# A change to a kernel

A Trainium2 kernel in raw Bass. Each change is traced through the code before it is run; then its result is given, and at the end why.

## The inputs

From the reference program:

~~~python
D_MODEL = 1024
BATCH = 1
SEQ = 512
DEPTH = 2
N_MIXERS = 2
N_RET_LAYERS = (DEPTH + 1) // 2
N_GDN_LAYERS = DEPTH // 2
RET_HEADS = 4
RET_QK_DIM = D_MODEL // RET_HEADS
RET_V_DIM = 2 * D_MODEL // RET_HEADS
RET_QK_W = RET_HEADS * RET_QK_DIM
RET_V_W = RET_HEADS * RET_V_DIM
RET_IN_W = 2 * RET_QK_W + 2 * RET_V_W
RET_CHUNK = 128
ROPE_BASE = 10000.0
GDN_HEADS = 8
GDN_K_DIM = D_MODEL // GDN_HEADS
GDN_V_DIM = D_MODEL // GDN_HEADS
GDN_QK_W = GDN_HEADS * GDN_K_DIM
GDN_V_W = GDN_HEADS * GDN_V_DIM
GDN_CONV_CH = 2 * GDN_QK_W + GDN_V_W
GDN_IN_W = GDN_CONV_CH + GDN_V_W + 2 * GDN_HEADS
GDN_CHUNK = 64
CONV_WIDTH = 4
D_FF = 4 * D_MODEL
EPS = 1e-6
kernel_name = "hybrid_retention_gated_deltanet_trunk"
_drawn_inputs = setup_inputs
def setup_inputs(seed: int = 0) -> dict:
    key = jax.random.key(seed)
    ks = jax.random.split(key, 16)
    nr, nd = N_RET_LAYERS, N_GDN_LAYERS
    nrm = jax.random.normal
    x = nrm(ks[0], (BATCH, SEQ, D_MODEL), jnp.float32)
    norm_gains = 1.0 + 0.02 * nrm(ks[1], (DEPTH, 4, D_MODEL), jnp.float32)
    ret_w_in = nrm(ks[2], (nr, D_MODEL, RET_IN_W), jnp.float32) * D_MODEL ** -0.5
    ret_gn_gain = 1.0 + 0.02 * nrm(ks[3], (nr, RET_V_W), jnp.float32)
    ret_w_out = nrm(ks[4], (nr, RET_V_W, D_MODEL), jnp.float32) * RET_V_W ** -0.5
    gdn_w_in = nrm(ks[5], (nd, D_MODEL, GDN_IN_W), jnp.float32) * D_MODEL ** -0.5
    gdn_conv_w = nrm(ks[6], (nd, CONV_WIDTH, GDN_CONV_CH), jnp.float32) * CONV_WIDTH ** -0.5
    gdn_a_log = jnp.log(jax.random.uniform(ks[7], (nd, GDN_HEADS), jnp.float32, 1.0, 16.0))
    dt = jnp.exp(jax.random.uniform(ks[8], (nd, GDN_HEADS), jnp.float32,
                                    float(np.log(1e-3)), float(np.log(1e-1))))
    gdn_dt_bias = dt + jnp.log(-jnp.expm1(-dt))
    gdn_norm_gain = 1.0 + 0.02 * nrm(ks[9], (nd, GDN_V_DIM), jnp.float32)
    gdn_w_out = nrm(ks[10], (nd, GDN_V_W, D_MODEL), jnp.float32) * GDN_V_W ** -0.5
    mlp_w_up = nrm(ks[11], (DEPTH, D_MODEL, D_FF), jnp.float32) * D_MODEL ** -0.5
    mlp_w_down = nrm(ks[12], (DEPTH, D_FF, D_MODEL), jnp.float32) * D_FF ** -0.5
    return {"x": x, "norm_gains": norm_gains,
            "ret_w_in": ret_w_in, "ret_gn_gain": ret_gn_gain, "ret_w_out": ret_w_out,
            "gdn_w_in": gdn_w_in, "gdn_conv_w": gdn_conv_w, "gdn_a_log": gdn_a_log,
            "gdn_dt_bias": gdn_dt_bias, "gdn_norm_gain": gdn_norm_gain, "gdn_w_out": gdn_w_out,
            "mlp_w_up": mlp_w_up, "mlp_w_down": mlp_w_down}
def setup_inputs(seed=0):
    import zlib
    import numpy as np
    out = dict(_drawn_inputs(seed))
    spreads = {}
    factors = {}
    for name, (base, spread) in spreads.items():
        noise = np.random.default_rng([zlib.crc32(name.encode()), seed]).standard_normal(out[name].shape)
        drawn = base * np.exp(spread * noise) if base else spread * noise
        out[name] = __import__('jax').numpy.asarray(drawn.astype(out[name].dtype))
    for name, factor in factors.items():
        out[name] = (out[name] * factor).astype(out[name].dtype)
    return out
~~~

## The kernel

This version passes the check below. Parts that the changes do not touch are left out, as marked.

~~~python
from contextlib import ExitStack
import numpy as np
import concourse.bass as bass
from concourse import mybir
F32 = mybir.dt.float32
F32R = mybir.dt.float32r
U8 = mybir.dt.uint8
BF16 = mybir.dt.bfloat16
ALU = mybir.AluOpType
ACT = mybir.ActivationFunctionType
AX = mybir.AxisListType
P = 128
D = 1024
T = 512
KT = D // P
TT = T // P
# ... lines 17 to 26 left out
GC = 512
# ... lines 28 to 55 left out
def hybrid_trunk(nc, x, norm_gains, ret_w_in, ret_gn_gain, ret_w_out, gdn_w_in, gdn_conv_w, gdn_a_log,
# ... lines 57 to 66 left out
    resid = plan.tile("resid", [P, TT, D], F32)
# ... lines 68 to 70 left out
    w_raw = plan.tile("w_raw", [P, 2, CK, GC], F32)
    w_hi = plan.tile("w_hi", [P, 2, CK, GC], F32R)
    w_lo = plan.tile("w_lo", [P, 2, CK, GC], F32R)
    gains_at = plan.place(8 * KB)
    gains = plan.tile("gains", [P, 2, D], F32, gains_at)
    SS_MIX, ROOT_MIX, SS_RES, ROOT_RES, NEWTON, RSTD_MIX, RSTD_RES, EPS_COL, SS_HALF, HALF_EPS = \
        0, 1, 2, 3, 4, 7, 8, 9, 10, 11
    eps = stat[:, EPS_COL, 0:1]
    big_at = plan.place(0)
    def big(name, shape, dtype, kb):
        made = plan.tile(name, shape, dtype, big_at + int(kb * KB))
        size = int(np.prod(shape[1:])) * {U8: 1, BF16: 2}.get(dtype, 4)
        assert big_at + int(kb * KB) + size <= nc.sbuf_usable_end
        return made
    normed = big("normed", [P, 2, D], F32, 64)
    mix = big("mix", [P, TT, D], F32, 80)
    warm = big("warm", [P, P + T], BF16, 0)
    raw_side = [big(f"raw_side{n}", [P, CK, GC], F32, 80 + 8 * n) for n in range(2)]
    RAW = [w_raw[:, 0, :, :], w_raw[:, 1, :, :]] + [t[:, :, :] for t in raw_side]
    qk_t = big("qk_t", [P, 2 * KT, T], F32, 0)
    v_tm = big("v_tm", [P, TT, 2 * D], F32, 32)
    gate = big("gate", [P, TT, 2 * D], F32, 64)
    rope_tmp = big("rope_tmp", [P, 4, T], F32, 64)
    rope = big("rope", [P, 2, T], F32, 72)
    score = plan.tile("score", [P, 2, TT, T], F32, act_at)
    decay = plan.tile("decay", [P, RH, T], F32, act_at + 16 * KB)
    bn = plan.tile("bn", [P, RH * TT, 16], F32, act_at + 24 * KB)
    centred = plan.tile("centred", [P, 3, RV], F32, act_at + 26 * KB)
    BN_MEAN, BN_VAR, BN_ROOT, BN_NEWTON, BN_RSTD = 6, 7, 8, 9, 12
    y_hi = big("y_hi", [P, VT, T], F32R, 0)
    y_lo = big("y_lo", [P, VT, T], F32R, 32)
    hid_hi = big("hid_hi", [P, HALF_TILES, T], F32R, 0)
    hid_lo = big("hid_lo", [P, HALF_TILES, T], F32R, 32)
    relu = big("relu", [P, 4, T], F32, 64)
    side_hi = [big(f"side_hi{n}", [P, CK, GC], F32R, 8 * n) for n in range(4)]
    side_lo = [big(f"side_lo{n}", [P, CK, GC], F32R, 32 + 8 * n) for n in range(4)]
# ... lines 107 to 112 stand in the diff
    gv = big("gv", [P, GH, T], F32, 16)
    gq = big("gq", [P, GH, T], F32, 32)
    gz = big("gz", [P, 2, TT, GC], F32, 48)
    neg_l_t = big("neg_l_t", [P, UNITS, P], F32, 64)
    k_tok = [plan.tile("k_tok0", [P, UNITS // 2, P], F32, gains_at), big("k_tok1", [P, UNITS // 2, P], F32, 64)]
    x_in = big("x_in", [P, GH, P], F32, 72)
    o_in = big("o_in", [P, GH, P], F32, 76)
    block_l = big("block_l", [P, BLOCK, BLOCK], F32, 56)
    block_tmp = big("block_tmp", [P, BLOCK, BLOCK], F32, 60)
    attn = big("attn", [P, UNITS, P], F32, 80)
    go_hi = big("go_hi", [P, KT, T], F32R, 0)
    go_lo = big("go_lo", [P, KT, T], F32R, 32)
    ba_hi = big("ba_hi", [P, KT, P], F32R, 32)
    ba_lo = big("ba_lo", [P, KT, P], F32R, 36)
    ba_t = big("ba_t", [P, T], F32, 56)
    ba_cols = big("ba_cols", [P, TT, 2 * GH], F32, 58)
    conv_rows = big("conv_rows", [CONV * 3 * KT, P], F32, 59)
    ba_raw = big("ba_raw", [P, KT, 2 * GH], F32, 96.25)
    col = big("col", [P, 13, UNITS], F32, 96.25)
    (BETA, G, NEG_GCUM, EXP_G, EXP_TOT, EXP_REST, SS_K, SS_Q, R_K, N_K, R_Q, S_U, S_V) = range(13)
    EXP_G_Q = SS_Q
    z_gain = big("z_gain", [P, P], F32, 97.875)
    conv_w = big("conv_w", [P, CONV, 3 * KT], F32, 98.875)
    head_rows = big("head_rows", [P, 4, GH], F32, 99.25)
    g_rows = big("g_rows", [UNITS, P], F32, 62)
    g_spread = nc.dram_tensor("g_spread", (UNITS, P), F32, kind="Internal").ap()
    ct = plan.tile("ct", [P, 16, UNITS], F32, dump_at)
    inv_t = plan.tile("inv_t", [P, UNITS, P], F32, act_at)
    upright = plan.tile("upright", [P, UNITS, BLOCK], F32, act_at + 16 * KB)
    half_prod = plan.tile("half_prod", [P, UNITS, BLOCK], F32, act_at + 20 * KB)
    pair = [plan.tile(f"pair{n}", [P, UNITS // 2, 2 * BLOCK], F32, act_at + (24 + 4 * n) * KB) for n in range(2)]
    states = [plan.tile(f"state{n}", [P, GH, P], F32, act_at + (16 + 12 * n) * KB) for n in range(2)]
    o_sq = plan.tile("o_sq", [P, GH, P], F32, act_at + 20 * KB)
    v_new = plan.tile("v_new", [P, GH, P], F32, act_at + 24 * KB)
# ... lines 147 to 168 left out
    with ExitStack() as ctx:
        bank = [ctx.enter_context(nc.psum_tensor(f"bank{n}", [P, T], F32)) for n in range(8)]
        sems = {}
        def sem(name):
            if name not in sems:
                sems[name] = ctx.enter_context(nc.semaphore(name))
            return sems[name]
# ... lines 176 to 209 left out
        def _(sp):
            def stream(start, groups, w, chunks, col0=0):
# ... lines 212 to 218 left out
                if c0 == 0:
                    sp.dma_start(resid[:, 0, :], x[0, 0:P, :]).then_inc(sem("x_landed0"), 16)
                    sp.dma_start(gains[:, 1, :], norm_gains[0, 0, :].partition_broadcast(P))\
                        .then_inc(sem("gains_landed"), 16)
                    load(0, 0, slice(col0, col0 + GC))
                    load(0, 1, slice(col0, col0 + GC))
                    for m in (2, 3):
                        sp.dma_start(resid[:, m, :], x[0, m * P:(m + 1) * P, :]).then_inc(sem(f"x_landed{m}"), 16)
                    for j in range(2):
                        sp.dma_start(raw_side[j][:, :, :], rows[:, j * CK:(j + 1) * CK, GC:2 * GC])\
                            .then_inc(sem(f"side_landed{j}"), 16)
                    sp.wait_ge(sem("dve_low"), 1)
                with sp.Fori(0 if c0 else 2, groups) as g:
                    cols = bass.ds(sp.snap(g * GC + col0), GC)
# ... lines 233 to 236 left out
                    stream(up, 4, mlp_w_up[layer], 2, half * FF // 2)
                    stream(down, 2, mlp_w_down[layer, half * FF // 2:(half + 1) * FF // 2, :], 4)
            stream(RET_QK, 12, ret_w_in[0], 2)
            stream(RET_OUT, 2, ret_w_out[0], 4)
            sp.dma_start(ba_raw[:, :, :], gdn_w_in[0].rearrange("(k p) n -> p k n", p=P)[:, :, 4 * D:GDN_IN])\
                .then_inc(sem("ba_landed"), 16)
            stream_mlp(0)
            for start, first in ((GDN_K, D), (GDN_V, 2 * D), (GDN_Q, 0), (GDN_Z, 3 * D)):
                stream(start, 2, gdn_w_in[0], 2, first)
            stream(GDN_OUT, 2, gdn_w_out[0], 2)
            stream_mlp(1)
            for m in range(TT):
                sp.wait_ge(sem("residual_low"), m + 1)
                sp.dma_start(out[0, m * P:(m + 1) * P, 0:GC], resid[:, m, 0:GC]).then_inc(sem("stored"), 16)
                sp.wait_ge(sem("residual_done"), 3 * TT + m + 1)
                sp.dma_start(out[0, m * P:(m + 1) * P, GC:D], resid[:, m, GC:D]).then_inc(sem("stored"), 16)
            sp.wait_ge(sem("stored"), 16 * 2 * TT)
        @block.gpsimd
        def _(pool):
            def low_part(raw, before, slot, pieces=1):
                for half in range(2):
                    pool.wait_ge(w_high, before + (half + 1))
                    for n in range(pieces):
                        k = half * CK // 2 + n
                        kt = slice(k, k + CK // 2 // pieces)
                        done = nc.gpsimd.tensor_tensor(LO[slot][:, kt, :], RAW[raw][:, kt, :],
                                                       HI[slot][:, kt, :].bitcast(F32), ALU.subtract)
                    done.then_inc(w_ready, 1)
            def low_parts(first, last):
                with pool.Fori(first // 2, last // 2) as i:
                    for s in range(2):
                        low_part(s, i * 4 + 2 * s, s)
            def low_side(c, slot, pieces=1):
                low_part(c if c < 4 else c % 2, 2 * c, slot, pieces)
# ... lines 271 to 277 stand in the diff
                    pool.wait_ge(sem("acts_transposed"), TT * (b - 1) + m + 3)
                    pool.wait_ge(sem("gains_landed"), GAINS_LANDED[b])
                    share = normed[:, m, GC:2 * GC]
                    nc.gpsimd.tensor_tensor(share, resid[:, m, GC:2 * GC], gains[:, 1, GC:2 * GC], ALU.mult)\
                        .then_inc(sem("share_gained"), 1)
            pool.memset(warm[:, :], 0.0).then_inc(sem("warm_cleared"), 1)
            low_side(0, 0)
            pool.wait_ge(w_high, 4)
            second = slice(CK // 2, CK)
            nc.gpsimd.tensor_tensor(LO[1][:, second, :], RAW[1][:, second, :], HI[1][:, second, :].bitcast(F32),
                                    ALU.subtract).then_inc(w_ready, 2)
            for j in (2, 3):
                low_side(j, HEAD_SLOTS[0][j])
            low_parts(4, RET_OUT[1] + 2)
            for n in range(RH * TT):
                h, m = n // TT, n % TT
                pool.wait_ge(sem("y_centred"), n + 1)
                y = gate[:, m, h * RV:(h + 1) * RV]
                nc.gpsimd.tensor_tensor(y, y, centred[:, n % 3, :], ALU.mult).then_inc(sem("y_gated"), 1)
            low_parts(RET_OUT[1] + 2, FIRST_CHUNK[1] - 2)
            low_side(FIRST_CHUNK[1] - 2, TAIL_SLOTS[2])
            low_side(FIRST_CHUNK[1] - 1, TAIL_SLOTS[3])
            norm_share(1)
            low_head(1)
            low_parts(FIRST_CHUNK[1] + 4, FIRST_CHUNK[2] - 2)
            low_side(FIRST_CHUNK[2] - 2, TAIL_SLOTS[2])
            low_side(FIRST_CHUNK[2] - 1, TAIL_SLOTS[3])
            norm_share(2)
            low_side(GDN_K[1], 0)
            low_side(GDN_K[1] + 1, 1)
# ... lines 308 to 313 stand in the diff
            def bound(h):
                pool.wait_ge(sem("tri_exped"), h + 1)
                units = attn[:, h * TT:(h + 1) * TT, :]
                nc.gpsimd.affine_select(units, units, [[0, TT], [1, P]], ALU.is_ge, 0.0, base=0, channel_multiplier=-1)                    .then_inc(sem("decay_made"), 1)
            for n in range(4):
                bound(2 * n)
                bound(2 * n + 1)
                low_side(GDN_Q[1] + n, n % 2)
            for c in range(GDN_Z[1], GDN_OUT[1]):
                low_side(c, c % 2, 2)
            pool.wait_ge(chunk_used, GDN_Z[2] + 2)
            pool.memset(inv_t[:, batch_units(0), :], 0.0).then_inc(sem("inv_t_cleared"), 1)
            pool.wait_ge(bank_full, 4 * GDN_OUT[0])
            pool.memset(inv_t[:, batch_units(1), :], 0.0).then_inc(sem("inv_t_cleared"), 1)
            pool.wait_ge(sem("inv_t_cleared"), 2)
            pool.wait_ge(sem("blocks_flipped"), 2)
            for batch in range(2):
                pool.memset(pair[batch][QUARTERS[0], :, BLOCK:2 * BLOCK], 0.0).then_inc(sem("pair_seeded"), 1)
                pool.wait_ge(sem("pair_seeded"), 3 * batch + 1)
                for i in range(2):
                    nc.gpsimd.tensor_copy(pair[batch][QUARTERS[i], :, small_cells(i)],
                                          upright[QUARTERS[i], batch_units(batch), :]).then_inc(sem("pair_seeded"), 1)
                pool.wait_ge(sem("pair_seeded"), 3 * batch + 3)
            for q in QUARTERS:
                nc.gpsimd.tensor_copy(inv_t[q, batch_units(1), q], flipped[q, batch_units(1), :])\
                    .then_inc(sem("late_seeded"), 1)
            pool.wait_ge(sem("late_seeded"), 4)
            low_part(0, 2 * GDN_OUT[1], 0)
            pool.wait_ge(emptied, 4 * GDN_OUT[0])
            for p in range(2):
                for m in range(TT):
                    z = gz[:, p, m, :].rearrange("p (h e) -> p h e", h=4)
                    nc.gpsimd.tensor_tensor(z, z, z_gain[:, :].rearrange("p (o e) -> p o e", o=1)
                                            .broadcast_to([P, 4, P]), ALU.mult).then_inc(sem("z_gained"), 1)
# ... lines 348 to 361 left out
            norm_share(3)
# ... lines 363 to 367 left out
        def _(pe):
            def three(dst, sta_hi, sta_lo, mov_hi, mov_lo, first, last):
                pe.matmul(dst, sta_hi, mov_hi, start=first, stop=False)
                pe.matmul(dst, sta_hi, mov_lo, start=False, stop=False)
                return pe.matmul(dst, sta_lo, mov_hi, start=False, stop=last)
            def part(c, j, parity, chunks, m, features_out, a_hi, a_lo, tokens=slice(0, T), fresh=False, slot=None,
                     halfway=None):
                hi, lo = HI[j % 2 if slot is None else slot], LO[j % 2 if slot is None else slot]
                mm = slice(m * P, (m + 1) * P)
                dst = bank[4 * parity + m][:, tokens] if features_out else bank[4 * parity + m][:, :]
                for kt in range(CK):
                    if fresh and kt % (CK // 2) == 0:
                        pe.wait_ge(w_ready, c * 2 + (2 * j + 1 + kt // (CK // 2)))
                    if halfway and kt == CK // 2:
                        halfway()
                    k = j * CK + kt
                    ends = (k == 0, k == chunks * CK - 1)
                    if features_out:
                        done = three(dst, hi[:, kt, mm], lo[:, kt, mm], a_hi[:, k, tokens], a_lo[:, k, tokens], *ends)
                    else:
                        done = three(dst, a_hi[:, k, mm], a_lo[:, k, mm], hi[:, kt, :], lo[:, kt, :], *ends)
                return done
            def group(c, parity, chunks, features_out, a_hi, a_lo, aside={}, tiles=None, ahead=None):
                for j in range(chunks):
                    if tiles is not None:
                        pe.wait_ge(tiles[0], tiles[1] + CK * (j + 1))
                    for m in range(4):
                        if ahead and j == 0:
                            ahead(m)
                        done = part(c, j, parity, chunks, m, features_out, a_hi, a_lo, fresh=m == 0)
                        if j == chunks - 1:
                            done.then_inc(bank_full, 1)
                        elif m == 3:
                            done.then_inc(chunk_used, 1)
                        if (j, m) in aside:
                            aside[j, m]()
# ... lines 404 to 413 stand in the diff
                    done = pe.transpose(turned(m, k), normed[:, m % 2, k * P:(k + 1) * P], ident)
                done.then_inc(sem("acts_transposed"), 1)
            def last_group(norm, start, a_hi, a_lo):
                g0, c0, _ = start
                c = c0 + 2
                pe.wait_ge(emptied, 4 * g0)
                for m, j in ((0, 0), (1, 0), (0, 1), (1, 1), (2, 0), (3, 0), (2, 1), (3, 1)):
                    if (m, j) == (3, 1):
                        turn_tile(norm, 0)
                    done = part(c, j, 1, 2, m, False, a_hi, a_lo, fresh=m == 0,
                                halfway=(lambda: turn_tile(norm, 1)) if (m, j) == (3, 1) else None)
                    if j:
                        done.then_inc(bank_full, 1)
                    elif m == 3:
                        done.then_inc(chunk_used, 1)
            def tail(norm, start, a_hi, a_lo):
                g0, c0, _ = start
                c = c0 + 4
                def one(m, j):
                    done = part(c, j, 1, 4, m, False, a_hi, a_lo, fresh=m == 0, slot=TAIL_SLOTS[j])
                    if j == 3:
                        done.then_inc(bank_full, 1)
                    elif m == 3:
                        done.then_inc(chunk_used, 1)
                pe.wait_ge(emptied, 4 * g0)
                for m in range(4):
                    one(m, 0)
                for j in range(1, 4):
                    one(0, j)
                    one(1, j)
                if norm == 4:
                    for m in (2, 3):
                        for j in range(1, 4):
# ... lines 447 to 882 left out
        def _(act):
# ... lines 884 to 912 left out
            def load_gains(b):
                for n, row in enumerate(GAIN_ROWS[b]):
                    if row is not None:
                        act.dma_start(gains[:, n, :], norm_gains[row[0], row[1], :].partition_broadcast(P))\
                            .then_inc(sem("gains_landed"), 16)
            def root(m, ss, to, bias, done):
                act.activation(stat[:, to, m:m + 1], stat[:, ss, m:m + 1], ACT.Sqrt, scale=1.0 / D, bias=bias)\
                    .then_inc(sem(done), 1)
            def sum_squares(src, m, where):
                chain.link(act.activation(dump[:, 0:src.shape[-1]], src, ACT.Square, accum_out=stat[:, where, m:m + 1]))
            def tail_splits(start):
                g0, c0, u0 = start
                act.wait_ge(chunk_used, u0 + 3 + 1)
                split_one(c0 + 4 + 2, TAIL_SLOTS[2])
                split_one(c0 + 4 + 3, TAIL_SLOTS[3])
            def half_squares(b):
                for m in range(TT):
                    act.wait_ge(emptied, 4 * (NEXT_GROUP[b] - 2) + m + 1)
                    act.activation(dump[:, 0:GC], mix[:, m, 0:GC], ACT.Square, accum_out=stat[:, SS_HALF, m:m + 1])\
                        .then_inc(sem("half_squared"), 1)
                    act.wait_ge(sem("half_squared"), TT * (b - 1) + m + 1)
            def mix_root(b, m):
                if b == 0:
                    return
                if b % 2:
                    act.wait_ge(bank_full, 4 * (NEXT_GROUP[b] - 1) + m + 1)
                    act.activation(dump[:, 0:GC], bank[4 + m][:, :], ACT.Square, accum_out=stat[:, SS_MIX, m:m + 1])\
                        .then_inc(sem("bank_squared"), 1)
                    act.wait_ge(sem("bank_squared"), TT * (b // 2) + m + 1)
                else:
                    act.wait_ge(emptied, 4 * (NEXT_GROUP[b] - 1) + m + 1)
                    sum_squares(mix[:, m, GC:2 * GC], m, SS_MIX)
                act.wait_ge(sem("half_eps_made"), TT * b)
                root(m, SS_MIX, ROOT_MIX, stat[:, HALF_EPS, m:m + 1], "mix_rooted")
            def resid_root(b, m):
                if b:
                    act.wait_ge(sem("residual_done"), TT * (b - 1) + m + 1)
                else:
                    act.wait_ge(sem(f"x_landed{m}"), 16)
# ... lines 952 to 960 stand in the diff
                act.wait_ge(sem("acts_transposed"), TT * b + m + 1)
                for first, n, src in turned_pieces(m):
                    done = act.activation(act_hi[:, first:first + n, m * P:(m + 1) * P], src, ACT.Copy)
                    if (first + n) % 4 == 0:
                        done.then_inc(sem("act_high"), 1)
            def head_splits(b, first, last):
                c = FIRST_CHUNK[b]
                for j in range(first, last):
                    split_one(c + j, HEAD_SLOTS[b][j])
            def third_split(start):
                g0, c0, u0 = start
                act.wait_ge(chunk_used, u0 + 1)
                split_one(c0 + 4, 0)
            def norms_of_last_mlp(ready):
                c, slots = FIRST_CHUNK[3], HEAD_SLOTS[3]
                mix_root(3, 0)
                mix_root(3, 1)
                resid_root(3, 0)
                act.wait_ge(chunk_used, ready)
                split_half(c, slots[0], 0)
                resid_root(3, 1)
                norm_share(3, 0)
                norm_share(3, 1)
                high_acts(3, 0)
                split_half(c, slots[0], 1)
                high_acts(3, 1)
                mix_root(3, 2)
                act.wait_ge(bank_full, 4 * NEXT_GROUP[3])
                head_splits(3, 1, 2)
# ... lines 990 to 995 stand in the diff
                high_acts(3, 3)
            def norms(b, ready):
                if b == 3:
                    norms_of_last_mlp(ready)
                    return
                mix_root(b, 0)
                mix_root(b, 1)
                resid_root(b, 0)
                if b:
                    norm_share(b, 0)
                resid_root(b, 1)
                if b:
                    norm_share(b, 1)
                    act.wait_ge(chunk_used, ready)
                if b:
                    head_splits(b, 0, 1)
                    high_acts(b, 0)
                    high_acts(b, 1)
                else:
                    act.wait_ge(w_landed[0], 16)
                    for m in range(2):
                        high_acts(0, m)
                        kt = slice(m * CK // 2, (m + 1) * CK // 2)
                        act.activation(HI[0][:, kt, :], w_raw[:, 0, kt, :], ACT.Copy).then_inc(w_high, 1)
                mix_root(b, 2)
                head_splits(b, 1, 2)
                mix_root(b, 3)
                resid_root(b, 2)
# ... lines 1024 to 1029 stand in the diff
                high_acts(b, 3)
            act.dma_start(resid[:, 1, :], x[0, P:2 * P, :]).then_inc(sem("x_landed1"), 16)
            act.dma_start(square[:, :, :], square_c).then_inc(sem("const_landed"), 16)
            act.wait_ge(sem("eps_set"), 1)
            chain.link(act.activation(stat[:, ROOT_MIX, 0:1], eps, ACT.Sqrt))
            norms(0, 0)
            act.dma_start(rope[:, :, :], rope_c).then_inc(sem("rope_landed"), 16)
            act.wait_ge(sem("normed"), TT)
            act.dma_start(gains[:, :, :].rearrange("p a n -> p (a n)"), ret_gn_gain[0].partition_broadcast(P))\
                .then_inc(sem("gn_gain_landed"), 16)
            third_split(RET_QK)
            for i in range(4):
                if i == 1:
                    act.wait_ge(bank_full, 4)
                    split_one(5, 1)
                elif i:
                    splits(RET_QK, i, 2, first=2 if i == 2 else 1)
                for m in range(4):
                    empty(RET_QK, i, i % 2, m, qk_t[:, 4 * i + m, :])
            with act.Fori(0, 2) as i2:
                for p in range(2):
                    i = i2 * 2 + p
                    splits(RET_V, i, 2)
                    for m in range(4):
                        empty(RET_V, i, p, m, v_tm[:, m, bass.ds(i * GC, GC)])
            act.wait_ge(sem("roped"), KT)
            for i in range(4):
                splits(RET_G, i, 2)
                if i == 3:
                    act.dma_start(decay[:, :, :], decay_c).then_inc(sem("decay_landed"), 16)
                for m in range(4):
                    empty(RET_G, i, i % 2, m, gate[:, m, i * GC:(i + 1) * GC], ACT.Silu)
            act.wait_ge(sem("gate_gained"), 4 * TT)
            load_gains(1)
# ... lines 1064 to 1097 left out
            def mlp(layer):
# ... lines 1099 to 1109 left out
                for half, (up, down) in enumerate(MLP[layer]):
# ... lines 1111 to 1119 left out
                    if half == 0:
                        for m in range(TT):
                            empty(down, 0, 0, m, mix[:, m, 0:GC])
                        splits(down, 1, 4)
                        for m in range(TT):
                            empty(down, 1, 1, m, mix[:, m, GC:2 * GC])
# ... lines 1126 to 1133 left out
            act.wait_ge(sem("normed"), 2 * TT)
            act.wait_ge(sem("normed_share"), 2)
# ... lines 1136 to 1309 left out
                    if h == 4 and between:
                        between()
                    if h % 4 == 0:
                        act.wait_ge(sem("o_out"), 2 * n + 1 + h // 4)
                    done = act.activation(o_sq[:, h, :], outs[:, h, n, :], ACT.Square, accum_out=on[:, n, 0, h:h + 1])
                done.then_inc(sem("o_squared"), 1)
                act.wait_ge(sem("o_squared"), n + 1)
                act.activation(on[:, n, 1, :], on[:, n, 0, :], ACT.Sqrt, scale=1.0 / P, bias=eps)\
                    .then_inc(sem("o_rooted"), 1)
            def scaled_heads(dst, b, q, n, column, done):
                for r in range(4):
                    h = 4 * q + r
                    u = h * TT + n
                    last = act.activation(dst[:, h, :], bank[b][:, r * P:(r + 1) * P], ACT.Copy,
                                          scale=col[:, column, u:u + 1])
                last.then_inc(sem(done), 1)
            for n in range(TT):
                if n:
                    square_out(n - 1)
                if n >= 2:
                    high_out(n - 2)
                for q in range(2):
                    act.wait_ge(sem("v_new_full"), 2 * n + q + 1)
                    scaled_heads(v_new, q, q, n, S_V, "v_new_made")
                    if n:
                        act.wait_ge(sem("cols_q"), 1)
                        act.wait_ge(sem("q_stated"), 2 * (n - 1) + q + 1)
                        act.wait_ge(sem("o_out"), 2 * (n - 1) + q + 1)
                        scaled_heads(o_in, 6 + q, q, n, EXP_G_Q, "o_in_made")
            act.wait_ge(sem("state_full"), 2 * (TT - 1))
            load_gains(3)
            square_out(TT - 1, lambda: high_out(TT - 2))
            high_out(TT - 1)
            splits(GDN_OUT, 0, 2, first=2)
# ... lines 1344 to 1351 stand in the diff
        def _(dve):
            chain = Chain(dve, "dve_step")
            link = chain.link
            def inv_root(x, root, temp, out_, scale=1.0, add=EPS, sign=1):
                t = [temp(n) for n in range(3)]
                dve.tensor_scalar(t[0], x, scale, add, ALU.mult, ALU.add)
                link(dve.reciprocal(t[1], root))
                if x.shape[-1] == 1:
                    link(dve.tensor_scalar(t[2], t[0], t[1], t[1], ALU.mult, ALU.mult))
                    link(dve.tensor_scalar(t[2], t[2], -0.5 * sign, 1.5 * sign, ALU.mult, ALU.add))
                    return dve.tensor_scalar(out_, t[2], t[1], None, ALU.mult)
                link(dve.tensor_tensor(t[2], t[0], t[1], ALU.mult))
                link(dve.tensor_tensor(t[2], t[2], t[1], ALU.mult))
                link(dve.tensor_scalar(t[2], t[2], -0.5, 1.5, ALU.mult, ALU.add))
                return dve.tensor_tensor(out_, t[1], t[2], ALU.mult)
            def col_of(n, m):
                return stat[:, n, m:m + 1]
            def first_half(b, more):
                g0 = NEXT_GROUP[b] - 2
                dve.wait_ge(sem("gains_landed"), GAINS_LANDED[b])
                dve.wait_ge(emptied, 4 * g0)
                for m in range(TT):
                    take_out(b, 0, m, more)
                for m in range(TT):
                    dve.wait_ge(sem("half_squared"), TT * (b - 1) + m + 1)
                    dve.tensor_scalar(col_of(HALF_EPS, m), col_of(SS_HALF, m), 1.0 / D, EPS, ALU.mult, ALU.add)\
                        .then_inc(sem("half_eps_made"), 1)
                    dve.tensor_tensor(mix[:, m, 0:GC], mix[:, m, 0:GC], gains[:, 0, 0:GC], ALU.mult)\
                        .then_inc(sem("half_gained"), 1)
            def take_out(b, p, m, more):
                dve.wait_ge(bank_full, 4 * (NEXT_GROUP[b] - 2 + p) + m + 1)
                dst = mix[:, m, p * GC:(p + 1) * GC]
                if p and not more:
                    dve.wait_ge(sem("bank_squared"), TT * (b // 2) + m + 1)
                    dve.tensor_tensor(dst, bank[4 + m][:, :], gains[:, 0, GC:2 * GC], ALU.mult).then_inc(emptied, 1)
                elif more:
                    dve.tensor_tensor(dst, dst, bank[4 * p + m][:, :], ALU.add).then_inc(emptied, 1)
                else:
                    dve.tensor_copy(dst, bank[4 * p + m][:, :]).then_inc(emptied, 1)
            def mix_rstd(b, m):
                dve.wait_ge(sem("mix_rooted"), TT * (b - 1) + m + 1)
                link(inv_root(col_of(SS_MIX, m), col_of(ROOT_MIX, m), lambda n: col_of(NEWTON + n, m),
                              col_of(RSTD_MIX, m), 1.0 / D, col_of(HALF_EPS, m)))
            def add_mix(b, m):
                dve.wait_ge(sem("half_gained"), TT * b)
                high = slice(GC, 2 * GC)
                dve.wait_ge(emptied, 4 * (NEXT_GROUP[b] - 1) + m + 1)
                if b % 2 == 0:
                    link(dve.tensor_tensor(mix[:, m, high], mix[:, m, high], gains[:, 0, high], ALU.mult))
                dve.scalar_tensor_tensor(resid[:, m, :], mix[:, m, :], col_of(RSTD_MIX, m), resid[:, m, :],
                                         ALU.mult, ALU.add).then_inc(sem("residual_done"), 1)
            def norm_tile(b, m):
                if b:
                    dve.wait_ge(sem("residual_done"), TT * (b - 1) + m + 1)
# ... lines 1406 to 1411 stand in the diff
                elif b:
                    dve.wait_ge(sem("acts_transposed"), TT * (b - 1) + m + 3)
                if b == 0:
                    dve.wait_ge(sem("gains_landed"), GAINS_LANDED[0])
                cols = slice(0, GC if b and m < 2 else D)
                dve.scalar_tensor_tensor(normed[:, m % 2, cols], resid[:, m, cols], col_of(RSTD_RES, m),
                                         gains[:, 1, cols], ALU.mult, ALU.mult).then_inc(sem("normed"), 1)
            def last_tile(m):
                low, high = slice(0, GC), slice(GC, 2 * GC)
                take_out(4, 1, m, True)
                dve.wait_ge(emptied, 4 * (NEXT_GROUP[4] - 1) + m + 1)
                gained = normed[:, m % 2, high]
                link(dve.tensor_tensor(gained, mix[:, m, high], gains[:, 0, high], ALU.mult))
                mix_rstd(4, m)
                dve.wait_ge(sem("half_gained"), TT * 4)
                dve.scalar_tensor_tensor(resid[:, m, low], mix[:, m, low], col_of(RSTD_MIX, m), resid[:, m, low],
                                         ALU.mult, ALU.add).then_inc(sem("residual_low"), 1)
                dve.scalar_tensor_tensor(resid[:, m, high], gained, col_of(RSTD_MIX, m), resid[:, m, high],
                                         ALU.mult, ALU.add).then_inc(sem("residual_done"), 1)
            def low_acts(b, m):
                for first, n, src in turned_pieces(m):
                    if first % 4 == 0:
                        dve.wait_ge(sem("act_high"), 2 * (TT * b + m) + first // 4 + 1)
                    where = (slice(None), slice(first, first + n), slice(m * P, (m + 1) * P))
                    done = dve.tensor_tensor(act_lo[where], src, act_hi[where].bitcast(F32), ALU.subtract)
                    if (first + n) % 4 == 0:
                        done.then_inc(sem("act_low"), 1)
            def norms(b, more=False):
                if b == 4:
                    for m in range(TT):
                        last_tile(m)
                elif b:
                    take_out(b, 1, 0, more)
                    mix_rstd(b, 0)
                    take_out(b, 1, 1, more)
                    add_mix(b, 0)
                    mix_rstd(b, 1)
                    add_mix(b, 1)
                if b == 4:
                    return
                norm_tile(b, 0)
                norm_tile(b, 1)
                low_acts(b, 0)
                if more:
                    take_out(b, 1, 2, more)
                low_acts(b, 1)
                if b and not more:
                    take_out(b, 1, 2, more)
                if b == 0:
                    first = slice(0, CK // 2)
                    dve.wait_ge(w_high, 3)
                    dve.tensor_tensor(LO[1][:, first, :], RAW[1][:, first, :], HI[1][:, first, :].bitcast(F32),
# ... lines 1464 to 1473 stand in the diff
            dve.memset(stat[:, :, :], EPS).then_inc(sem("eps_set"), 1)
            dve.wait_ge(sem("eps_set"), 1)
            norms(0)
            dve.wait_ge(sem("rope_landed"), 16)
            cos, sin = rope[:, 0, :], rope[:, 1, :]
            for n in range(KT):
                dve.wait_ge(emptied, 2 * n + 2)
                x1, x2 = qk_t[:, 2 * n, :], qk_t[:, 2 * n + 1, :]
                dve.tensor_tensor(rope_tmp[:, 0, :], x1, cos, ALU.mult)
                dve.tensor_tensor(rope_tmp[:, 1, :], x2, sin, ALU.mult)
                dve.tensor_tensor(rope_tmp[:, 2, :], x1, sin, ALU.mult)
                link(dve.tensor_tensor(rope_tmp[:, 3, :], x2, cos, ALU.mult))
                dve.tensor_tensor(x1, rope_tmp[:, 0, :], rope_tmp[:, 1, :], ALU.subtract)
                dve.tensor_tensor(x2, rope_tmp[:, 2, :], rope_tmp[:, 3, :], ALU.add).then_inc(sem("roped"), 1)
                dve.wait_ge(sem("roped"), n + 1)
            dve.wait_ge(sem("gn_gain_landed"), 16)
            with dve.Fori(0, 4) as i:
                for m in range(TT):
                    dve.wait_ge(emptied, i * 4 + (4 * RET_G[0] + m + 1))
                    g = gate[:, m, bass.ds(i * GC, GC)]
                    dve.tensor_tensor(g, g, gains[:, :, :].rearrange("p a n -> p (a n)")[:, bass.ds(i * GC, GC)],
                                      ALU.mult).then_inc(sem("gate_gained"), 1)
            dve.wait_ge(sem("gate_gained"), 4 * TT)
            dve.wait_ge(sem("decay_landed"), 16)
            def decayed(h):
                for i in range(TT):
                    dve.wait_ge(sem("scored"), TT * h + i + 1)
                    if h >= 2:
                        dve.wait_ge(sem("attended"), TT * (h - 1))
                    dve.tensor_tensor(score[:, h % 2, i, i * P:T], bank[i][:, 0:T - i * P],
                                      decay[:, h, 0:T - i * P], ALU.mult).then_inc(sem("decayed"), 1)
            def inverted(n):
                dve.wait_ge(sem("gn_rooted"), n + 1)
# ... lines 1507 to 1805 left out
~~~

## The check

Each version is built for the chip and then run in the instruction-level simulator with its race detector on. The run must end, and the outputs must be finite and agree with the reference within bounds. A version can fail by a data race, a semaphore race, a deadlock, NaN or inf, wrong values, a read of memory that it has not written, or a refusal by the build. The simulator fills memory that was never written with NaN and refuses most reads of bytes that still belong to an earlier tile.

## Change 1, to the kernel above

~~~diff
--- before.py
+++ after.py
@@ -107,6 +107,8 @@
     HI = [w_hi[:, 0, :, :], w_hi[:, 1, :, :]] + [t[:, :, :] for t in side_hi]
     LO = [w_lo[:, 0, :, :], w_lo[:, 1, :, :]] + [t[:, :, :] for t in side_lo]
     TAIL_SLOTS = (0, 1, 0, 2)
+    SHARED = (0, 0, 2, 5)
+    NORMED = (0, 4, 8, 11)
     HEAD_SLOTS = [(0, 1, 4, 5), (0, 1, 3, 4), (0, 1, 3, 4), (0, 1, 4, 5)]
     relu_sq = big("relu_sq", [P, 4, T], F32, 72)
     gk = big("gk", [P, GH, T], F32, 0)
@@ -271,7 +273,14 @@
             def low_head(b):
                 c = FIRST_CHUNK[b]
                 for j in (0, 1, 2, 3):
+                    if b == 3 and j == 2:
+                        third_share(b)
                     low_side(c + j, HEAD_SLOTS[b][j])
+            def third_share(b):
+                pool.wait_ge(sem("residual_done"), TT * (b - 1) + 3)
+                pool.wait_ge(sem("acts_transposed"), TT * b + 1)
+                nc.gpsimd.tensor_tensor(normed[:, 0, :], resid[:, 2, :], gains[:, 1, :], ALU.mult)\
+                    .then_inc(sem("share_gained"), 1)
             def norm_share(b):
                 for m in range(2):
                     pool.wait_ge(sem("residual_done"), TT * (b - 1) + m + 1)
@@ -308,6 +317,7 @@
             pool.wait_ge(bank_full, 4 * GDN_K[0])
             pool.memset(ba_hi[:, :, :].bitcast(F32), 0.0)
             pool.memset(ba_lo[:, :, :].bitcast(F32), 0.0).then_inc(sem("ba_cleared"), 1)
+            third_share(2)
             low_side(GDN_K[1] + 2, HEAD_SLOTS[2][2])
             low_side(GDN_K[1] + 3, HEAD_SLOTS[2][3])
             low_parts(GDN_K[1] + 4, GDN_Q[1])
@@ -404,10 +414,13 @@
             def turn_tile(b, m):
                 if b and m < 2:
                     pe.wait_ge(emptied, 4 * (NEXT_GROUP[b] - 1))
-                pe.wait_ge(sem("normed"), TT * b + m + 1)
+                if b > 1 and m == 2:
+                    pe.wait_ge(sem("normed_share"), SHARED[b] + 3)
+                else:
+                    pe.wait_ge(sem("normed"), NORMED[b] + (m if b > 1 and m == 3 else m + 1))
                 if m < 2:
                     if b:
-                        pe.wait_ge(sem("normed_share"), 2 * (b - 1) + m + 1)
+                        pe.wait_ge(sem("normed_share"), SHARED[b] + m + 1)
                 else:
                     pe.wait_ge(sem("act_low"), 2 * (TT * b + m))
                 for k in range(KT):
@@ -952,9 +965,9 @@
                 sum_squares(resid[:, m, :], m, SS_RES)
                 root(m, SS_RES, ROOT_RES, eps, "resid_rooted")
             def norm_share(b, m):
-                act.wait_ge(sem("share_gained"), 2 * (b - 1) + m + 1)
+                act.wait_ge(sem("share_gained"), SHARED[b] + m + 1)
                 act.wait_ge(sem("rstd_made"), TT * b + m + 1)
-                share = normed[:, m, GC:2 * GC]
+                share = normed[:, 0, :] if m == 2 else normed[:, m, GC:2 * GC]
                 act.activation(share, share, ACT.Copy, scale=stat[:, RSTD_RES, m:m + 1])\
                     .then_inc(sem("normed_share"), 1)
             def high_acts(b, m):
@@ -990,6 +1003,7 @@
                 mix_root(3, 3)
                 resid_root(3, 2)
                 head_splits(3, 2, 3)
+                norm_share(3, 2)
                 resid_root(3, 3)
                 head_splits(3, 3, 4)
                 high_acts(3, 2)
@@ -1024,6 +1038,8 @@
                 if b == 2:
                     act.wait_ge(bank_full, 4 * NEXT_GROUP[b])
                 head_splits(b, 2, 3)
+                if b == 2:
+                    norm_share(2, 2)
                 resid_root(b, 3)
                 head_splits(b, 3, 4)
                 high_acts(b, 2)
@@ -1344,8 +1360,8 @@
             splits(GDN_OUT, 1, 2, last=1)
             half_squares(3)
             norms(3, GDN_OUT[2] + 2)
-            act.wait_ge(sem("normed"), 4 * TT)
-            act.wait_ge(sem("normed_share"), 6)
+            act.wait_ge(sem("normed"), NORMED[3] + 3)
+            act.wait_ge(sem("normed_share"), SHARED[3] + 3)
             load_gains(4)
             mlp(1)
         @block.vector
@@ -1406,6 +1422,8 @@
                 dve.wait_ge(sem("resid_rooted"), TT * b + m + 1)
                 inv_root(col_of(SS_RES, m), col_of(ROOT_RES, m), lambda n: col_of(NEWTON + n, m),
                          col_of(RSTD_RES, m), 1.0 / D).then_inc(sem("rstd_made"), 1)
+                if b > 1 and m == 2:
+                    return
                 dve.wait_ge(sem("rstd_made"), TT * b + m + 1)
                 if m >= 2:
                     dve.wait_ge(sem("acts_transposed"), TT * b + m - 1)
@@ -1464,10 +1482,14 @@
                                       ALU.subtract).then_inc(sem("dve_low"), 1)
                 if b:
                     take_out(b, 1, 3, more)
-                    for m in (2, 3):
-                        mix_rstd(b, m)
-                        add_mix(b, m)
-                norm_tile(b, 2)
+                    mix_rstd(b, 2)
+                    add_mix(b, 2)
+                    mix_rstd(b, 3)
+                    if b > 1:
+                        norm_tile(b, 2)
+                    add_mix(b, 3)
+                if b < 2:
+                    norm_tile(b, 2)
                 norm_tile(b, 3)
                 low_acts(b, 2)
                 low_acts(b, 3)
~~~

### Trace

1. The diff, hunk by hunk.
- Constants: `SHARED = (0, 0, 2, 5)` and `NORMED = (0, 4, 8, 11)`, bases for `normed_share`/`share_gained` and for `normed`.
- Pool: `third_share(b)` reads `resid[:, 2, :]` and `gains[:, 1, :]`, writes `normed[:, 0, :]`, increments `share_gained`. It is called in `low_head` for b == 3 before chunk 2.
- Pool: `third_share(2)` is called after the `ba_lo` memset.
- PE: `turn_tile` waits use the new bases; for b > 1, m == 2 the wait is on `normed_share`.
- ACT: `norm_share` takes m == 2, scaling all of `normed[:, 0, :]` in place. It is called in the norms for b = 3 and b = 2.
- ACT: waits before `load_gains(4)` become `NORMED[3] + 3` and `SHARED[3] + 3`.
- DVE: `norm_tile` returns early for b > 1, m == 2. `norm_tile(b, 2)` moves between `mix_rstd(b, 3)` and `add_mix(b, 3)` for b > 1.

2. Count of `normed`. DVE increments once per full `norm_tile`. b = 0 gives 1..4 and b = 1 gives 5..8. For b = 2, tiles 0, 1, 3 give 9, 10, 11; for b = 3 they give 12, 13, 14. PE at b = 2 waits 9, 10 and, for m == 3, `NORMED[2] + 3` = 11. At b = 3 it waits 12, 13, 14. At b = 1, m = 2 and 3 give 7 and 8. The printed ACT wait `2 * TT` = 8 before the b = 2 gains still means the end of b = 1. The last wait is 14. All match.

3. Count of `share_gained` and `normed_share`. b = 1 gives 1, 2; b = 2 gives 3, 4, 5; b = 3 gives 6, 7, 8. ACT waits `SHARED[b] + m + 1`: for b = 1 it is 1, 2; for b = 2 it is 3, 4, 5; for b = 3 it is 6, 7, 8. PE uses the same values. The untouched wait `normed_share >= 2` belongs to b = 1. Each semaphore has one incrementing engine among the printed lines, so no other increment can meet a wait. A further wait on `3 * TT` of `normed` would lie in left-out lines; none is printed.

4. Is `normed[:, 0, :]` free when the pool writes it? Tile 0 of norm b sits there: low half from DVE, high half from pool and ACT. PE reads it in `turn_tile(b, 0)` after waiting on both `normed` and `normed_share`, then `done.then_inc(sem("acts_transposed"), 1)` makes the count `TT * b + 1`. The pool waits exactly `acts_transposed, TT * b + 1`: 9 at b = 2, 13 at b = 3. This closes both the WAR against PE and the WAW against DVE and ACT. Transposes on PE complete in program order by the Trainium skill's TensorE page, so the last transpose's increment covers all eight.

5. Are the pool's inputs ready? `residual_done` becomes `TT * (b - 1) + 3` at `add_mix(b, 2)`: 7 at b = 2, 11 at b = 3. DVE is a strict FIFO, and increments are attached to the writing instruction. `resid[:, 2, :]` is complete, both halves, by that single `scalar_tensor_tensor`. For gains, `third_share` has no wait of its own. `norm_share(2)` stands earlier in the pool stream and waits `GAINS_LANDED[2]`; `norm_share(3)` is printed before the lines that close the pool stream, where `low_head(3)` must stand. The broadcast DMA fills the whole row `gains[:, n, :]`, so columns 0..511 land too.

6. Are gains overwritten under the pool's new read? `load_gains(4)` waits `normed_share` 8, which follows ACT's tile-2 scaling, which follows `share_gained` 8. Closed. `k_tok0` shares the gains bytes after b = 2. The pool's read precedes PE's tile-2 transpose, and the activations feeding K depend on it; the writer of `k_tok0` is left out, but its data comes from that projection.

7. ACT's in-place scaling. It waits `share_gained` for the pool's bytes and `rstd_made, TT * b + 3` for `RSTD_RES` column 2. DVE increments `rstd_made` once for each tile before the early return, so counts stay 4 per norm. The early return skips the wait on `rstd_made`: does any DVE instruction then read that column unsynchronised? The only DVE reader was the removed multiply. The next inverse root uses columns of m = 3. Closed by the `temp(n)` column index m.

8. Moved DVE lines. `mix_rstd(b, 3)` writes `NEWTON` and `RSTD_MIX` at m = 3; `norm_tile(b, 2)` writes `NEWTON` and `RSTD_RES` at m = 2. `mix_rstd` ends in `link`, so `add_mix(b, 3)` still reads a finished `RSTD_MIX`. The earlier use of `NEWTON` at m = 2 was linked as well. `norm_tile(b, 3)` afterwards waits `residual_done` +4, `rstd_made` +4 and `acts_transposed, TT * b + 2`, as needed for `normed[:, 1, :]`.

9. Can the new order deadlock at b = 2? ACT order: `high_acts` 0 and 1, `mix_root(2, 2)`, split 1, `mix_root(2, 3)`, `resid_root(2, 2)`, `bank_full`, split 2, `norm_share(2, 2)`, `resid_root(2, 3)`. DVE, after `take_out` 3, needs `mix_rooted` 2 then 3, both issued before `norm_share`. `norm_tile(2, 2)` needs `resid_rooted` for tile 2, issued before it, and that root needs only `residual_done` 7. The pool reaches `third_share` after low parts 0 and 1, whose highs ACT has issued, and after the `bank_full` wait that ACT also has. `third_share` needs DVE and PE's tile 0 only. Split 2 can need raw buffer 0, freed by the pool's low part of chunk 0, earlier in the pool stream. No cycle.

10. b = 3. `take_out(3, 1, 3)` waits `bank_squared` 8, produced by `mix_root(3, 3)` before `norm_share(3, 2)`. The pool's `low_head` has finished chunks 0 and 1, so raw buffers 0 and 1 are free for chunks 2 and 3. `residual_done` 11 needs no pool action after that. ACT's split 2 precedes `norm_share`, and the pool handles chunk 2 only after `third_share`, which does not wait on it. `resid_root(3, 3)` needs `add_mix(3, 3)`, which follows `norm_tile(3, 2)`; its requirement `resid_root(3, 2)` was issued earlier. No cycle.

11. PE's PSUM safety at tile 2: the dropped `normed` wait used to imply `take_out(b, 1, 3)`. Is it still implied? `normed_share` +3 follows `rstd_made` +3, which DVE issues after `take_out(b, 1, 3)`. ACT's own bank square at b = 3 also precedes its scaling. The `act_low` wait for tiles 0 and 1 is unchanged.

12. Later writers of bytes 64..72 KB. Among them, `norm_share(3)` and `norm_tile(3, 0)` wait `acts_transposed` for b = 2 tile 2 (11). `relu` shares the region, and its data derives from the finished transposes. Operands are fp32 SBUF for the pool, legal; ACT copies with a per-partition scale, as before. Values: (resid · gain) · rstd against (resid · rstd) · gain, only rounding apart. No allocation grows.

13. Every new access has an order and every count agrees. The riskiest is the pool's full write of `normed[:, 0, :]`, closed by `pool.wait_ge(sem("acts_transposed"), TT * b + 1)`; the riskiest wait chain, ACT on the pool at `norm_share(b, 2)`, is acyclic. What remains are left-out lines that might count `normed`. The forecast is a pass.

Verdict before the run: it passes the check (chance of passing: 88 in 100).

### Result

The version passed the check.

## Why change 1 passed

A near version deadlocked:

~~~text
DeadlockException: Deadlock detected!
simulate(): machine quiescent with 12 timeline(s) still parked — deadlock:
  Core 0: PL waits for ACT, ACT waits for PL.
  The program has branches, so an instruction said to be still to come may never run.
  Core 0: PL is stuck at I-815 (TensorTensor, kernel.py:264): w_high (Sem102) is 134 and must be >= 135. ACT I-8856 (Activation, kernel.py:900) would add 1, but comes 4 instructions after I-8849, where ACT is stuck; 89 more instructions would add to it.
[cut]
~~~

From that version to this one:

~~~diff
--- before.py
+++ after.py
@@ -274,5 +274,5 @@
                 c = FIRST_CHUNK[b]
                 for j in (0, 1, 2, 3):
-                    if b > 1 and j == 2:
+                    if b == 3 and j == 2:
                         third_share(b)
                     low_side(c + j, HEAD_SLOTS[b][j])
@@ -318,4 +318,5 @@
             pool.memset(ba_hi[:, :, :].bitcast(F32), 0.0)
             pool.memset(ba_lo[:, :, :].bitcast(F32), 0.0).then_inc(sem("ba_cleared"), 1)
+            third_share(2)
             low_side(GDN_K[1] + 2, HEAD_SLOTS[2][2])
             low_side(GDN_K[1] + 3, HEAD_SLOTS[2][3])
~~~

The easiest place to break was ACT's new `norm_share(2, 2)`, which waits for `share_gained` at `SHARED[2] + 2 + 1` = 5. `norm_share(2)` on the pool brings the count only to 4. The fifth increment comes from the separate call `third_share(2)`, placed before `low_side(GDN_K[1] + 2, HEAD_SLOTS[2][2])`.

The near version had `if b > 1 and j == 2:` inside `low_head` and no separate call. The printed pool stream writes out the b = 2 head as `low_side` calls, so that condition did not reach it.

The message fits this. The printed `stream` calls put 64 chunks before `GDN_K`, so the pool's wait for `w_high` 135 is the first half of chunk 67, `GDN_K[1] + 3`. The pool had passed chunk 66 without a third share. ACT issues that chunk's split only after `norm_share(2, 2)` and `resid_root(b, 3)`. ACT's stuck instruction is likely the `share_gained` wait; the cut message does not name its semaphore.

The deciding rule comes from the code: an increment must stand in the stream ahead of every wait that depends, through the other engine, on it. In this version `third_share(2)` needs `residual_done` 7 and `acts_transposed` 9, which need neither chunk 66 nor 67.

The trace in hindsight. Step 9 decided it: it followed ACT to `norm_share(2, 2)` and the pool to `third_share` after low parts 0 and 1. Step 3 supplied the count of 5, and step 13 named the ACT wait on the pool as the riskiest chain.

Step 5 placed `low_head(3)` in left-out lines ("must stand"), and step 10 relied on it. Step 6 rested partly on the left-out writer of `k_tok0`, and step 12 on the left-out `relu` stage. The pass settles for the simulator that no left-out wait on `normed` broke and that these orders held. It settles nothing about the chip.

To carry over. When an engine gains a wait on a helper's increment, check that the producer's stream really calls that helper for each index used. Here one head went through `low_head` and another was written out inline, so a condition inside the helper did not reach it.
